# A change to a kernel

A Trainium2 kernel in raw Bass. Each change is traced through the code before it is run; then its result is given, and at the end why.

## The inputs

From the reference program:

~~~python
D_MODEL = 1024
BATCH = 1
SEQ = 512
DEPTH = 2
CHUNK = 64
Q_BLOCK = 128
MLA_HEADS = 8
MLA_NOPE = 64
MLA_ROPE = 32
MLA_V = 64
Q_LORA = 384
KV_LORA = 256
ROPE_THETA = 10000.0
FOX_HEADS = 8
FOX_HEAD_DIM = 64
CONV_CHANNELS = 512
CONV_WIDTH = 31
FFN_HIDDEN = -(-8 * D_MODEL // (3 * 256)) * 256
N_BRANCHES = 3
RMS_EPS = 1e-6
LN_EPS = 1e-5
IN_SIZES = (
    Q_LORA,
    KV_LORA,
    MLA_ROPE,
    FOX_HEADS * FOX_HEAD_DIM,
    FOX_HEADS * FOX_HEAD_DIM,
    FOX_HEADS * FOX_HEAD_DIM,
    FOX_HEADS,
    2 * CONV_CHANNELS,
    N_BRANCHES * D_MODEL,
)
IN_WIDTH = int(sum(IN_SIZES))
IN_SPLITS = [int(v) for v in np.cumsum(IN_SIZES)[:-1]]
kernel_name = "hybrid_mla_fox_conformer_gated"
~~~

The reference program's inputs, by name, type and shape:

~~~text
x: float32 [1, 512, 1024]
positions: int32 [1, 512]
norm_mix_g: float32 [2, 1024]
w_in: float32 [2, 1024, 6312]
b_gate: float32 [2, 3072]
q_norm_g: float32 [2, 384]
w_uq: float32 [2, 384, 768]
kv_norm_g: float32 [2, 256]
w_ukv: float32 [2, 256, 1024]
b_forget: float32 [2, 8]
dw_kernel: float32 [2, 31, 512]
dw_bias: float32 [2, 512]
conv_ln_g: float32 [2, 512]
conv_ln_b: float32 [2, 512]
w_bo_a: float32 [2, 512, 1024]
w_bo_b: float32 [2, 512, 1024]
w_bo_c: float32 [2, 512, 1024]
w_out: float32 [2, 1024, 1024]
norm_ffn_g: float32 [2, 1024]
w_ffn_gate: float32 [2, 1024, 2816]
w_ffn_up: float32 [2, 1024, 2816]
w_ffn_down: float32 [2, 2816, 1024]
final_norm_g: float32 [1024]
~~~

## The kernel

This version passes the check below. Parts that the changes do not touch are left out, as marked.

~~~python
from contextlib import ExitStack, contextmanager
import numpy as np
import concourse.bass as bass
from concourse import mybir
F32 = mybir.dt.float32
F32R = mybir.dt.float32r
BF16 = mybir.dt.bfloat16
I32 = mybir.dt.int32
ALU = mybir.AluOpType
ACT = mybir.ActivationFunctionType
AX_X = mybir.AxisListType.X
P = 128
DEPTH, D, T = 2, 1024, 512
DT = D // P
TT = T // P
Q_LORA, KV_LORA = 384, 256
NOPE, ROPE, VDIM, HEADS = 64, 32, 64, 8
PAIRS = HEADS // 2
CONV, TAPS = 512, 31
CT = CONV // P
FFN = 2816
FT = FFN // P
THETA = 10000.0
RMS_EPS, LN_EPS = 1e-6, 1e-5
MLA_SCALE = (NOPE + ROPE) ** -0.5
FOX_SCALE = NOPE ** -0.5
CHUNK_MASK = 64
MASKED = -1e30
C_Q = 0
C_KV = C_Q + Q_LORA
C_KR = C_KV + KV_LORA
C_QB = C_KR + ROPE
C_KB = C_QB + HEADS * NOPE
C_VB = C_KB + HEADS * NOPE
C_F = C_VB + HEADS * NOPE
C_CONV = C_F + HEADS
C_GATE = C_CONV + 2 * CONV
IN_WIDTH = C_GATE + 3 * D
PARAMS = (("norm_mix_g", 8), ("norm_ffn_g", 8), ("b_gate", 24), ("q_norm_g", 3), ("kv_norm_g", 2), ("dw_bias", 4),
          ("conv_ln_g", 4), ("conv_ln_b", 4))
R_MIX, R_FFN, R_BG, R_Q, R_KV, R_DWB, R_LNG, R_LNB = (sum(n for _, n in PARAMS[:i]) for i in range(8))
ROWS = sum(n for _, n in PARAMS)
G_ROWS = [DEPTH * sum(n for _, n in PARAMS[:i]) + (DT if i else 0) for i in range(8)]
PARAM_ROWS = DEPTH * ROWS + DT
MISC = 2 * ROPE + HEADS
CONV_CH, LAT_CH, UP_CH, QKV_CH, MERGE_CH, OUT_CH, FFN_CH, DOWN_CH = 8, 8, 8, 12, 48, 8, 44, 24
CHUNKS = CONV_CH + LAT_CH + UP_CH + QKV_CH + MERGE_CH + OUT_CH + FFN_CH + DOWN_CH
TILES = 8 + 6 + 14 + 12 + 48 + 8 + 44 + 8
EVENTS = 8 + 8 + 15 + 12 + 48 + 8 + 44 + 24
EVACS = TILES - 8
BANKS = 4
SCORE_BANKS = 3
STEPS = 2 * HEADS * TT
RAW, SPLIT = 4, 2
DOWN_K = (8, 8, 6)
RAW_CREDIT, EVAC_CREDIT, EXP_CREDIT, TURN_CREDIT, O_CREDIT, STD_CREDIT = RAW, BANKS, SCORE_BANKS, 2, 1, 1
CONV_TAPS = (0, 0, 1, 1, 2, 2, 3, 3)
UP_TAPS = (1, 1, 0, 0, 0, 0, 1, 1)
LN_TURNS = 3
PASS2_TURNS = D // P // 2
SWISH = ((), (0, 1, 2), (3,), ())
OC_LOW = ((), (0, 1), (2,), (3,))
FEED = ("v0", "q0", "k0", "v1", "q1", "k1", "v2", "q2", "k2", "v3", "q3", "k3", "g0", "g1", "g2", "g3", "g4", "g5")
FEED_STEPS = (4, 3, 3, 4, 3, 4, 3, 4, 3, 3, 4, 3, 4, 3, 4, 3, 4, 3)
FEED_END = [sum(FEED_STEPS[:n + 1]) - 1 for n in range(len(FEED))]
FEED_UNITS = [u for n in FEED_STEPS for u in {3: (3, 3, 2), 4: (2, 2, 2, 2)}[n]] + [3, 3]
GATES_AHEAD = 3
V_TURN_STEPS = {12: 0, 20: 1, 28: 2, 36: 3}
PASS1 = [(3, c) for c in range(4)] + [(j, c) for j in range(GATES_AHEAD) for c in (2, 3)] + [(j, c) for j in range(4, 8) for c in range(4)]
PASS1_TAPS = [3, 3, 2, 2] + [1] * 6 + [3, 3, 2, 2]
STEP_TAPS = [1 + (g % 3 == 1) if g < 62 else 0 for g in range(64)]
TAP_LIST = [(0, k) for k in range(sum(CONV_TAPS) + sum(UP_TAPS))]
# ... lines 73 to 75 left out
P_AT = (0, P, 3 * P, 6 * P)
FOX_ORDER = ((0, 0, 0), (1, 0, P), (0, 3, 2 * P), (1, 3, 6 * P), (0, 1, 0), (1, 1, 2 * P), (0, 2, 4 * P), (1, 2, 7 * P))
CUM_ROWS = 32 + HEADS
P_T_STEP = 3 * P
P_T_SIZE = 3 * P_T_STEP + T
CHUNK_LIST = (
# ... lines 82 to 92 left out
RING_COUNTS = [16 * sum(c[3] for c in CHUNK_LIST[i::RAW]) for i in range(RAW)]
SQUARES, FEEDS = 5 + CT + 2 * DT, 5 + CT + DT + DT + FT + DT
LAT_AT = {2: (0, 1), 3: (2,), 4: (3, 4)}
LAST = (len(PASS1) + 16 + 8 + FFN // P * 2 + 8) % BANKS
UP_TILES = (2, 2, 1, 1, 2, 2, 0, TT)
UP_EVENTS = (2, 2, 1, 1, 2, 2, 1, TT)
HALVES = [(i + ROPE // 2) % ROPE for i in range(ROPE)]
LAT, CONVS, UP, QKV, MERGE, MERGE2, OUT, FF, DOWN = 0, 8, 16, 24, 36, 68, 84, 92, 136
X_BLOCKS = 4
WARM = (8, 4)
X_TILES = DT // X_BLOCKS
X_COPIES = (4, 5, 3, 2, 6, 7)
X_EARLY = 2
OWN = 1 + 4 + 2 + STEPS + DT + 1 + FT
TWO_PI = 2 * np.pi
ROUND = 1.5 * 2.0 ** 23
PI_PARTS = (6.28125, 4058 / 2.0 ** 21, 3.0199160e-7)
PI_DOWN = 3.1415925
def split_views(kind, size, to, of):
    H = ROPE // 2
    if kind == "misc":
        a = of[:, 0:4 * (ROPE + HEADS)].rearrange("p (k c) -> p k c", k=4)
        b = to[:, 0:4 * MISC].rearrange("p (k c) -> p k c", k=4)
        return [(b[:, :, 0:ROPE], a[:, :, 0:ROPE]), (b[:, :, ROPE:ROPE + H], a[:, :, H:ROPE]),
                (b[:, :, ROPE + H:2 * ROPE], a[:, :, 0:H]), (b[:, :, 2 * ROPE:MISC], a[:, :, ROPE:ROPE + HEADS])]
    return [(to[:, 0:size], of[:, 0:size])]
def step_of(g):
    pair, s = g // 8, g % 8
    return (pair, s // 4, s % 4, P_AT[s % 4]) if pair < PAIRS else (pair, *FOX_ORDER[s])
def score_slot(g):
    return (g + 2) % SCORE_BANKS
def tile_of(t, j):
    return t[:, bass.ds(j, 1), :].rearrange("p a t -> p (a t)")
class Count:
    def __init__(self, start=0):
        self.n, self.dyn = start, 0
    def add(self, by=1):
        self.n += by
        return self.value
    @property
    def value(self):
        return self.dyn + self.n
@contextmanager
def repeat(eng, times, per):
    with eng.Fori(0, times) as i:
        old = [(c, c.n, c.dyn) for c, _ in per]
        for c, by in per:
            if by:
                c.dyn = c.dyn + i * by
        yield i
        for (c, by), (_, n, _) in zip(per, old):
            assert c.n - n == by, f"a turn adds {c.n - n}, not {by} ({[k for k, (q, _) in enumerate(per) if q is c]})"
        for (c, by), (_, n, dyn) in zip(per, old):
            c.n, c.dyn = n + by * times, dyn
def layers(per):
    for l in range(DEPTH):
        old = [c.n for c, _ in per]
        yield l
        for (c, by), n in zip(per, old):
            assert l == DEPTH - 1 or c.n - n == by, f"a layer adds {c.n - n}, not {by}"
def trunk(nc, dram, out):
    KB = 1024
    base = nc.sbuf_base + (-nc.sbuf_base) % 64
    free = [base]
    def at(name, off, shape, dt=F32):
        return nc.alloc_sbuf_tensor_at(name, shape, dt, offset=off)
    def sb(name, shape, dt=F32):
        size = int(np.prod(shape[1:])) * (2 if dt == BF16 else 4)
        t = at(name, free[0], shape, dt)
        free[0] += size + (-size) % 32
        assert free[0] <= nc.sbuf_usable_end, (name, free[0] - nc.sbuf_usable_end)
        return t
# ... lines 165 to 177 left out
    out_g = [at(f"out_g{i}", u_off + 2 * i * KB, [P, T]) for i in range(4)]
    c_off = free[0]
    c_acc = sb("c_acc", [P, CT, T])
    ones = sb("ones", [P, P])
    ident = sb("ident", [P, P])
    ident_b = sb("ident_b", [P, P], BF16)
    mask_b = sb("mask_b", [P, P], BF16)
    params = sb("params", [P, PARAM_ROWS])
    par = sb("par", [P, ROWS + DT])
    dwk = sb("dwk", [P, CT, DEPTH * TAPS])
    dwk_l = sb("dwk_l", [P, CT, TAPS])
    b_f = sb("b_f", [P, DEPTH])
    exp_sink = sb("exp_sink", [P, 1])
    b_l = sb("b_l", [P, 1])
    eps_t = sb("eps_t", [P, 3])
    neg_max = sb("neg_max", [P, 4])
    row_sum = sb("row_sum", [P, 4])
    row_inv = sb("row_inv", [P, 4])
    std_col = sb("std_col", [P, TT])
    rstd_col = sb("rstd_col", [P, TT])
    cum_x = sb("cum_x", [P, T], F32R)
    head_col = sb("head_col", [P, PAIRS])
    r0 = free[0]
    free[0] += 91 * KB
    assert free[0] <= nc.sbuf_usable_end, free[0] - nc.sbuf_usable_end
    q_t = at("q_t", r0, [P, HEADS, T])
    k_t = at("k_t", r0 + 16 * KB, [P, HEADS, T])
    v_n = at("v_n", r0 + 32 * KB, [P, TT, HEADS * VDIM])
    oa_hi = at("oa_hi", r0 + 40 * KB, [P, PAIRS, T], F32R)
    oa_lo = at("oa_lo", r0 + 48 * KB, [P, PAIRS, T], F32R)
    ob_hi = at("ob_hi", r0 + 56 * KB, [P, PAIRS, T], F32R)
    ob_lo = at("ob_lo", r0 + 64 * KB, [P, PAIRS, T], F32R)
    p_b = at("p_b", r0 + 72 * KB, [P, 10 * P])
    p_t = [at(f"p_t{e}", r0 + 77 * KB + 4 * e * P_T_SIZE, [P, TT * P_T_STEP + 3 * P]) for e in range(2)]
    o_raw = at("o_raw", tmp_off + 4 * KB, [P, T])
    c_hi = at("c_hi", r0 + 40 * KB, [P, 5, T], F32R)
    c_lo = at("c_lo", r0 + 50 * KB, [P, 5, T], F32R)
    rstd_q = at("rstd_q", r0 + 60 * KB, [P, T])
    rstd_kv = at("rstd_kv", r0 + 62 * KB, [P, T])
    lat_sq = [at(f"lat_sq{i}", r0 + (64 + 2 * i) * KB, [P, T]) for i in range(2)]
    lat_acc = at("lat_acc", r0 + 68 * KB, [P, T])
    lat_std = at("lat_std", r0 + 70 * KB, [P, T])
    kv_std = at("kv_std", c_off + 2 * KB, [P, T])
    c_raw = at("c_raw", r0 + 72 * KB, [P, 5, T])
    rope_t = at("rope_t", r0 + 72 * KB, [P, 4, T])
    misc_t = at("misc_t", r0 + 82 * KB, [P, T])
    f_sum = at("f_sum", r0 + 88 * KB, [P, T])
    head_of = at("head_of", tmp_off + 6 * KB, [P, PAIRS, P], F32R)
    key_a = at("key_a", r0 + 84 * KB, [P, T])
    key_b = at("key_b", r0 + 86 * KB, [P, T])
# ... lines 228 to 255 left out
    with ExitStack() as ctx:
        bank = [ctx.enter_context(nc.psum_tensor(f"bank{i}", [P, 512], F32)) for i in range(8)]
# ... lines 258 to 260 left out
        def sem(name):
            return ctx.enter_context(nc.semaphore(name))
# ... lines 263 to 267 left out
        evac_act = sem("evac_act")
        rope_put = sem("rope_put")
        rope_turned = sem("rope_turned")
        lat_ready = sem("lat_ready")
        pool_own = sem("pool_own")
# ... lines 273 to 287 left out
        cum_ready = sem("cum_ready")
        cum_zero = sem("cum_zero")
        cum_hi = sem("cum_hi")
        cum_put = sem("cum_put")
        kr_ready = sem("kr_ready")
        kr_put = sem("kr_put")
# ... lines 294 to 296 left out
        mask_put = sem("mask_put")
# ... lines 298 to 301 left out
        turn_done = sem("turn_done")
        turn_out = sem("turn_out")
# ... lines 304 to 340 left out
        def passed(eng):
            eng.sem_inc(wait_held, 1)
        block = ctx.enter_context(nc.Block())
        @block.sync
        def _(sp):
            n = [0]
            freed = Count()
            def load(*parts):
                slot = n[0] % RAW
                sp.wait_ge(lo_done, freed.add())
                passed(sp)
                for to, src in parts:
                    sp.dma_start(to(raw[slot]), src).then_inc(raw_ready[slot], 16)
                n[0] += 1
            def block_of(w, row, k_tiles, col):
                src = w[bass.ds(row, k_tiles * P), bass.ds(col, P)].rearrange("(k p) c -> p k c", p=P)
                load((lambda r: r[:, 0:k_tiles * P].rearrange("p (k c) -> p k c", k=k_tiles), src))
            w_in, w_out, w_gate, w_up, w_down = (dram[k] for k in ("w_in", "w_out", "w_ffn_gate", "w_ffn_up", "w_ffn_down"))
            w_bo = [dram[k] for k in ("w_bo_a", "w_bo_b", "w_bo_c")]
            def x_block(i):
                cols = slice(i * X_TILES * P, (i + 1) * X_TILES * P)
                sp.dma_start(x_rows[:, :, cols], dram["x"][:, cols].rearrange("(t p) c -> p t c", p=P)).then_inc(in_x[i], 16)
            for l in layers([(freed, CHUNKS)]):
# ... lines 364 to 371 left out
                if l == 0:
# ... lines 373 to 377 left out
                    sp.dma_start(dw_rows[0:DEPTH * TAPS, :], dram["dw_kernel"]).then_inc(in_dw, 16)
                    sp.dma_start(pos_i[:], dram["positions"].broadcast_to([P, T])).then_inc(in_pos, 16)
                    with nc.allow_non_contiguous_dma("16 biases"):
                        sp.dma_start(b_f[2 * ROPE:MISC, :], dram["b_forget"].rearrange("l h -> h l")).then_inc(in_bf, 16)
# ... lines 382 to 393 left out
                def heads_of(w, row, k_tiles, width, col, cols, b):
                    parts = []
                    for k in range(k_tiles):
                        src = w[bass.ds(row + k * P, P), 4 * b * width:(4 * b + 4) * width].rearrange("p (h c) -> p h c", c=width)
                        to = lambda r, k=k: r[:, 4 * cols * k:4 * cols * (k + 1)].rearrange("p (h c) -> p h c", h=4)
                        parts.append((to, src[:, :, col:col + cols]))
                    load(*parts)
# ... lines 401 to 409 left out
                for at_n, name in enumerate(FEED[:QKV_CH]):
                    block_of(w_in, row, DT, C_QB + "qkv".index(name[0]) * HEADS * NOPE + int(name[1]) * P)
                for g in range(2 * GATES_AHEAD):
                    block_of(w_in, row, DT, C_GATE + g % 2 * D + g // 2 * P)
# ... lines 414 to 437 left out
            sp.wait_ge(put_done, TT * 16)
        @block.gpsimd
        def _(pool):
            sq, zero, stat = Count(DT), Count(), Count()
            pv, evac, fed, ohi, ol = Count(), Count(EVAC_CREDIT), Count(DT), Count(O_CREDIT), Count(O_CREDIT)
            own, fz, rt = Count(), Count(), Count()
            def clear(acc):
                nc.gpsimd.memset(acc[:], 0.0).then_inc(acc_zero, 1)
                pool.wait_ge(acc_zero, zero.add())
            def add_square(acc, ring, i):
                pool.wait_ge(sq_ready, sq.add())
                nc.gpsimd.tensor_tensor(acc[:], acc[:], ring[i % 2][:], ALU.add).then_inc(sq_added, 1)
                pool.wait_ge(sq_added, sq.value)
            def pair_low(pair):
                hi_out, lo_out = (oa_hi, ob_hi)[pair // PAIRS], (oa_lo, ob_lo)[pair // PAIRS]
                pool.wait_ge(o_hi_done, ohi.add())
                nc.gpsimd.tensor_tensor(lo_out[:, pair % PAIRS, :], o_raw[:], hi_out[:, pair % PAIRS, :].bitcast(F32),
                                        ALU.subtract).then_inc(o_lo_done, 1)
                pool.wait_ge(o_lo_done, ol.add())
                passed(pool)
            for s, credit in ((lo_done, RAW_CREDIT), (evac_done, EVAC_CREDIT), (exp_done, EXP_CREDIT),
                              (turn_out, TURN_CREDIT), (o_hi_done, O_CREDIT), (o_lo_done, O_CREDIT), (std_ready, STD_CREDIT),
                              (sq_ready, DT), (sq_added, DT)):
                pool.sem_inc(s, credit)
            nc.gpsimd.memset(ones[:], 1.0).then_inc(zero_ok, 1)
            nc.gpsimd.memset(eps_t[:, 0:1], RMS_EPS).then_inc(zero_ok, 1)
            nc.gpsimd.memset(eps_t[:, 1:2], LN_EPS).then_inc(zero_ok, 1)
            nc.gpsimd.memset(eps_t[:, 2:3], RMS_EPS / MLA_SCALE ** 2).then_inc(zero_ok, 1)
            nc.gpsimd.memset(u_pad[:, :, 0:TAPS - 1], 0.0).then_inc(zero_ok, 1)
            for l in layers([(sq, SQUARES), (zero, 5), (stat, 6), (pv, HEADS),
                                      (evac, EVACS), (fed, FEEDS), (ohi, HEADS), (ol, HEADS), (own, 2), (fz, 1), (rt, 2)]):
                pool.wait_ge(stat_done, stat.add())
                passed(pool)
# ... lines 471 to 479 left out
                F = slice(2 * ROPE, MISC)
                pool.wait_ge(evac_done, evac.add(6))
                passed(pool)
                nc.gpsimd.tensor_scalar(key_a[F, :], misc_t[F, :], b_l[F, :], 0.0, ALU.add, ALU.min).then_inc(forget_m, 1)
                nc.gpsimd.tensor_scalar(misc_t[F, :], misc_t[F, :], b_l[F, :], None, ALU.add).then_inc(pool_own, 1)
                pool.wait_ge(forget_m, fz.add())
                passed(pool)
                nc.gpsimd.tensor_scalar(f_sum[F, :], key_a[F, :], 2.0, None, ALU.mult).then_inc(pool_own, 1)
                pool.wait_ge(pool_own, own.add(2))
                nc.gpsimd.tensor_tensor(f_sum[F, :], f_sum[F, :], misc_t[F, :], ALU.subtract).then_inc(forget_z, 1)
                pool.wait_ge(forget_z, fz.value)
                M = slice(NOPE + ROPE, NOPE + ROPE + TT)
                if l == 0:
                    pool.wait_ge(trig, 2)
                    pool.wait_ge(const_ok, 3)
                nc.gpsimd.memset(q_t[M, :, :], 0.0).then_inc(mask_zero, 1)
                nc.gpsimd.memset(k_t[M, :, :], 0.0).then_inc(mask_zero, 1)
                pool.wait_ge(mask_zero, 2 * (l + 1))
                half = ones[M, 0:CHUNK_MASK].unsqueeze(1).broadcast_to([TT, HEADS, CHUNK_MASK])
                for b in range(TT):
                    mine = ident[M, NOPE + ROPE + b:NOPE + ROPE + b + 1]
                    first, second = b * P, b * P + CHUNK_MASK
                    nc.gpsimd.tensor_scalar(q_t[M, :, first:first + CHUNK_MASK], half, mine, None, ALU.mult).then_inc(mask_put, 1)
                    nc.gpsimd.tensor_scalar(k_t[M, :, second:second + CHUNK_MASK], half, mine, MASKED, ALU.mult, ALU.mult).then_inc(mask_put, 1)
                pool.wait_ge(mask_put, 2 * TT * (l + 1))
                if l == 0:
                    nc.gpsimd.tensor_scalar(cum_x[:], ident[:].unsqueeze(1).broadcast_to([P, TT, P]), 0.0, None, ALU.mult).then_inc(cum_zero, 1)
                    pool.wait_ge(cum_zero, 1)
                    nc.gpsimd.memset(head_col[:], 0.0).then_inc(cum_zero, 1)
                    pool.wait_ge(cum_zero, 2)
                    for n in range(4):
                        first = 32 * n + n // 2
                        nc.gpsimd.tensor_copy(head_col[32 * n:32 * n + HEADS, :],
                                              ident[32 * n:32 * n + HEADS, first:first + HEADS:2]).then_inc(cum_zero, 1)
                        pool.wait_ge(cum_zero, 3 + n)
                pool.wait_ge(cum_ready, l + 1)
                passed(pool)
                for e in range(2):
                    nc.gpsimd.tensor_copy(cum_x[64 * e:64 * e + HEADS, :], f_sum[F, :]).then_inc(cum_hi, 1)
                    pool.wait_ge(cum_hi, 2 * l + 1 + e)
                nc.gpsimd.tensor_copy(head_of[:], head_col[:].unsqueeze(2).broadcast_to([P, PAIRS, P])).then_inc(cum_put, 1)
                pool.wait_ge(cum_put, 3 * l + 1)
                for e in range(2):
                    nc.gpsimd.tensor_tensor(cum_x[64 * e + 32:64 * e + CUM_ROWS, :], f_sum[F, :], cum_x[64:64 + HEADS, :].bitcast(F32),
                                            ALU.subtract).then_inc(cum_put, 1)
                    pool.wait_ge(cum_put, 3 * l + 2 + e)
                evac.add(CONV_CH + 2)
                for g in range(HEADS):
                    if g % 4 == 0:
                        pool.wait_ge(rope_turned, rt.add())
                    rows = slice(ROPE * (g % 4), ROPE * (g % 4 + 1))
                    nc.gpsimd.tensor_tensor(q_t[NOPE:NOPE + ROPE, g, :], rope_t[rows, g // 4 * 2, :],
                                            rope_t[rows, g // 4 * 2 + 1, :], ALU.add).then_inc(rope_put, 1)
                evac.add(12)
                for pair in range(2 * PAIRS):
                    if pair:
                        pair_low(pair - 1)
                pair_low(2 * PAIRS - 1)
                pool.wait_ge(pv_done, pv.add(HEADS))
                passed(pool)
                clear(ln_acc)
                for j in range(CT):
                    add_square(ln_acc, ln_sq, j)
                stat.add(2)
                pool.wait_ge(feed_lo, fed.add(5 + CT))
                passed(pool)
                clear(x_acc)
                for j in range(DT):
                    add_square(x_acc, x_sq, j)
                pool.wait_ge(stat_done, stat.add())
                passed(pool)
                clear(x_acc)
                for j in range(DT if l < DEPTH - 1 else DT - 1):
                    add_square(x_acc, x_sq, j)
                evac.add(EVACS - 20 - 8)
                fed.add(FEEDS - 5 - CT)
        @block.scalar
        def _(act):
            ev, evac, sqa, stat, own, lr = Count(), Count(EVAC_CREDIT), Count(DT), Count(), Count(), Count()
            mt, olo = Count(), Count(O_CREDIT)
            vt, mx, tn, pv, ohi, fl, kr, yr, fr, ce, co = (Count() for _ in range(11))
            rr = [Count() for _ in range(RAW)]
            def split(i):
                size, kind, _, dmas = CHUNK_LIST[i % CHUNKS]
                slot = i % RAW
                act.wait_ge(raw_ready[slot], rr[slot].add(16 * dmas))
                act.wait_ge(mm_done, ev.add(CHUNK_LIST[(i - 2) % CHUNKS][2]))
                last = None
                for to, of in split_views(kind, size, w_hi[i % SPLIT], raw[slot]):
                    last = nc.scalar.copy(to, of)
                last.then_inc(hi_done, 1)
            def feed(src, gain, hi, sq, i, first=False):
                nc.scalar.activation(hi, src, ACT.Copy, scale=gain).then_inc(feed_hi, 1)
                if not first:
                    act.wait_ge(sq_added, sqa.value - 1)
                    passed(act)
                sqa.add()
                nc.scalar.activation(sq[i % 2][:], src, ACT.Square).then_inc(sq_ready, 1)
            def root(std, size, eps, scale=1.0):
                act.wait_ge(stat_done, stat.add())
                nc.scalar.activation(std[:], stat_bank[:], ACT.Sqrt, scale=1.0 / (size * scale ** 2),
                                     bias=eps_t[:, eps:eps + 1]).then_inc(std_ready, 1)
            def row_squares(first, last):
                for t in range(first, last):
                    nc.scalar.activation(row_sq[:, t, :], x_rows[:, t, :], ACT.Square, accum_out=row_sum[:, t:t + 1]).then_inc(row_done, 1)
            def first_root():
                row_squares(2, TT)
                act.wait_ge(row_done, TT)
                nc.scalar.activation(std_col[:], row_sum[:], ACT.Sqrt, scale=1.0 / D, bias=eps_t[:, 0:1]).then_inc(col_std, 1)
            def first_rstd():
                act.wait_ge(stat_done, stat.add())
                nc.scalar.copy(rstd_x[:], stat_bank[:]).then_inc(std_ready, 1)
            def first_tables():
                act.wait_ge(par_turned, 2)
                nc.scalar.copy(params[:, DEPTH * DT:PARAM_ROWS], o_bank[:, DEPTH * DT:PARAM_ROWS])
                nc.scalar.copy(dwk[:], o_bank[:, P:P + CT * DEPTH * TAPS].rearrange("p (c k) -> p c k", c=CT)).then_inc(par_ok, 1)
            def angle_tables():
                act.wait_ge(angles, 2)
                nc.scalar.activation(cos_t[:], tmp[2][:], ACT.Sin).then_inc(trig, 1)
                nc.scalar.activation(sin_t[:], tmp[3][:], ACT.Sin, scale=const_sb[:, 3 * P + 1:3 * P + 2]).then_inc(trig, 1)
            def exp_table():
                nc.scalar.activation(exp_sink[:], eps_t[:, 0:1], ACT.Exp)
            def attention():
                def turn(g):
                    act.wait_ge(turn_done, tn.add())
                    if g % 8 == 0:
                        if g:
                            act.wait_ge(pv_done, pv.value)
                        pv.add()
                    _, e, q, _ = step_of(g)
                    to = p_t[e][:, q * P:q * P + (q + 1) * P_T_STEP].rearrange("p (k c) -> p k c", c=P_T_STEP)[:, :, 0:P]
                    nc.scalar.copy(to, t_bank[g % 2][:, 0:(q + 1) * P].rearrange("p (k q) -> p k q", q=P)).then_inc(turn_out, 1)
                def pair_out(pair):
                    hi_out = (oa_hi, ob_hi)[pair // PAIRS]
                    act.wait_ge(pv_done, ohi.add())
                    act.wait_ge(o_lo_done, olo.value)
                    olo.add()
                    nc.scalar.copy(o_raw[:], o_bank[:])
                    nc.scalar.copy(hi_out[:, pair % PAIRS, :], o_bank[:]).then_inc(o_hi_done, 1)
                for g in range(STEPS):
                    pair, s = g // 8, g % 8
# ... lines 621 to 652 left out
            def first_split(c):
                act.wait_ge(raw_ready[c], rr[c].add(16))
                nc.scalar.copy(w_hi[c][:], raw[c][:]).then_inc(hi_done, 1)
# ... lines 656 to 669 left out
            for l in layers([(ev, EVENTS), (evac, EVACS), (sqa, SQUARES), (stat, 6), (own, 1), (lr, 5), (mt, EVENTS), (olo, HEADS), (vt, PAIRS),
# ... lines 671 to 673 left out
                for c in range(LAT_CH):
# ... lines 675 to 685 left out
                    if c in (0, 1, 3, 4, 5):
                        act.wait_ge(evac_done, evac.add())
                        act.wait_ge(sq_added, sqa.value - 1)
                        sqa.add()
# ... lines 690 to 698 left out
                for c in range(CONV_CH):
                    split(CONVS + c + 2)
                    evac.add()
                    if c % 2 == 0:
                        act.wait_ge(evac_done, evac.value)
                        nc.scalar.activation(tmp[1][:], tmp[0][:], ACT.Sigmoid).then_inc(sig_done, 1)
                    if c == 1:
# ... lines 706 to 712 left out
                    if 3 <= c < 7:
                        if c == 3:
                            act.wait_ge(kr_ready, kr.add())
                        nc.scalar.copy(k_t[NOPE:NOPE + ROPE, 2 * c - 6:2 * c - 4, :],
                                       key_a[0:ROPE, :].unsqueeze(1).broadcast_to([ROPE, 2, T])).then_inc(kr_put, 1)
                mt.add(LAT_CH + CONV_CH)
                for c in range(UP_CH):
# ... lines 720 to 743 left out
                for m, (j, c) in enumerate(PASS1):
# ... lines 745 to 750 left out
                    if c < 2:
                        act.wait_ge(evac_done, evac.value)
                        nc.scalar.activation(gate[c][:], tmp[c][:], ACT.Sigmoid,
                                             bias=par[:, R_BG + c * DT + j:R_BG + c * DT + j + 1]).then_inc(sig_done, 1)
# ... lines 755 to 775 left out
                def pass2(i, turn=0):
                    for c in range(4):
                        split(MERGE2 + 4 * turn + c + 2)
                        evac.add()
                        e = c // 2
                        if c % 2 == 0:
                            act.wait_ge(evac_done, evac.value)
                            nc.scalar.activation(gate[e][:], tmp[e][:], ACT.Sigmoid,
                                                 bias=par[:, bass.ds(i * 2 + (R_BG + 2 * DT + e), 1)]).then_inc(sig_done, 1)
                        else:
                            act.wait_ge(y_ready, yr.add())
                            nc.scalar.copy(tile_of(y_hi, i * 2 + e), y_sum[e][:]).then_inc(feed_hi, 1)
# ... lines 788 to 790 left out
                with repeat(act, 2, [(ev, 4), (evac, 4), (sqa, 4), *((r, 16) for r in rr)]) as i:
                    for c in range(4):
                        split(OUT + c + 2)
                        act.wait_ge(evac_done, evac.add())
                        j = i * 4 + c
                        feed(tile_of(x_t, j), par[:, bass.ds(j + R_FFN, 1)], tile_of(h_hi, j), x_sq, c)
                def hidden(i, first=False):
                    for c in range(4):
                        split(FF + c + 2)
                        if first and c == 0:
                            root(x_std, D, 0)
                        evac.add()
                        if c % 2 == 0:
                            act.wait_ge(evac_done, evac.value)
                            nc.scalar.activation(tmp[1][:], tmp[0][:], ACT.Sigmoid).then_inc(sig_done, 1)
                        else:
                            act.wait_ge(ff_ready, fr.add())
                            nc.scalar.copy(tile_of(f_hi, i * 2 + c // 2), tmp[2][:]).then_inc(feed_hi, 1)
# ... lines 809 to 811 left out
                for i in range(2):
                    for c in range(12):
# ... lines 814 to 816 left out
                        if c % 3 == 2:
                            act.wait_ge(evac_done, evac.add())
                            j = i * 4 + c // 3
                            if not last:
# ... lines 821 to 837 left out
        def _(dve):
# ... lines 839 to 842 left out
            def mine(ins):
                ins.then_inc(dve_own, 1)
                dve.wait_ge(dve_own, own.add())
            def mine_later(ins):
                ins.then_inc(dve_own, 1)
                own.add()
            def mine_now():
                dve.wait_ge(dve_own, own.value)
            def split(i):
                size, kind = CHUNK_LIST[i % CHUNKS][:2]
                dve.wait_ge(hi_done, hi.add())
                h, last = w_hi[i % SPLIT], None
                for (to, of), (part, _) in zip(split_views(kind, size, w_lo[i % SPLIT], raw[i % RAW]),
                                               split_views(kind, size, h, raw[i % RAW])):
                    last = nc.vector.tensor_tensor(to, of, part.bitcast(F32), ALU.subtract)
                last.then_inc(lo_done, 1)
            tiles = [0]
            def tile_ready():
                dve.wait_ge(mm_done, mm.add())
                tiles[0] += 1
                return (tiles[0] - 1) % BANKS
            def evacuated(ins):
                ins.then_inc(evac_done, 1)
                out_n.add()
            def evacuated_here():
                dve.wait_ge(evac_done, out_n.value)
            def scaled(to, b, by, rows=slice(0, P), scale=None):
                if scale is None:
                    return nc.vector.tensor_tensor(to, s_bank[b][rows, :], by[rows, :], ALU.mult)
                return nc.vector.scalar_tensor_tensor(to, s_bank[b][rows, :], scale, by[rows, :], ALU.mult, ALU.mult)
            def feed_low(src, gain, h, lo):
                dve.wait_ge(feed_hi, fh.add())
                if gain is None:
                    ins = nc.vector.tensor_tensor(lo, src, h.bitcast(F32), ALU.subtract)
                else:
                    ins = nc.vector.scalar_tensor_tensor(lo, src, gain, h.bitcast(F32), ALU.mult, ALU.subtract)
                ins.then_inc(feed_lo, 1)
            def factor(root_t, to):
                dve.wait_ge(std_ready, std.add())
                nc.vector.reciprocal(to[:], root_t[:]).then_inc(rstd_ready, 1)
                dve.wait_ge(rstd_ready, rst.add())
                passed(dve)
            def part_of_factor(n, root_t, to):
                if n == 0:
                    dve.wait_ge(std_ready, std.add())
                part = slice(n * P, (n + 1) * P)
                ins = nc.vector.reciprocal(to[:, part], root_t[:, part])
                if n == 3:
                    ins.then_inc(rstd_ready, 1)
                    dve.wait_ge(rstd_ready, rst.add())
            last_tile = [None]
            def tap(c, k):
                if taps.n % (CT * TAPS):
                    dve.wait_ge(tap_done, taps.value - (last_tile[0] not in (None, c)))
                last_tile[0] = c
                if k == 0:
                    ins = nc.vector.tensor_scalar(c_acc[:, c, :], u_pad[:, c, 0:T], dwk_l[:, c, 0:1],
                                                  par[:, R_DWB + c:R_DWB + c + 1], ALU.mult, ALU.add)
                else:
                    ins = nc.vector.scalar_tensor_tensor(c_acc[:, c, :], u_pad[:, c, k:k + T], dwk_l[:, c, k:k + 1],
                                                         c_acc[:, c, :], ALU.mult, ALU.add)
                ins.then_inc(tap_done, 1)
                taps.add()
            def attention():
                def normalise(g):
                    n = g % 4
                    _, _, q, p_at = step_of(g)
                    dve.wait_ge(exp_done, ex.add())
                    mine(nc.vector.reciprocal(row_inv[:, n:n + 1], row_sum[:, n:n + 1]))
                    p = p_b[:, p_at:p_at + (q + 1) * P]
                    nc.vector.tensor_scalar(p, p, row_inv[:, n:n + 1], None, ALU.mult).then_inc(norm_done, 1)
# ... lines 914 to 951 left out
            def first_split(i):
                dve.wait_ge(hi_done, hi.add())
                nc.vector.tensor_tensor(w_lo[i][:], raw[i][:], w_hi[i][:].bitcast(F32), ALU.subtract).then_inc(lo_done, 1)
            copied = iter(X_COPIES)
            def copy_x():
                j = next(copied)
                nc.vector.tensor_copy(x_t[:, j, :], x_bank[j][:]).then_inc(x_ready, 1)
# ... lines 959 to 967 left out
                def step(ins):
                    ins.then_inc(table_step, 1)
                    dve.wait_ge(table_step, steps.add())
# ... lines 971 to 995 left out
            def first_factor():
                dve.wait_ge(col_std, 1)
                nc.vector.reciprocal(rstd_col[:], std_col[:]).then_inc(rstd_ready, 1)
                dve.wait_ge(rstd_ready, rst.add())
                nc.vector.tensor_tensor(x_diag[:].rearrange("p (t q) -> p t q", t=TT), ident[:].unsqueeze(1).broadcast_to([P, TT, P]),
                                        rstd_col[:].unsqueeze(2).broadcast_to([P, TT, P]), ALU.mult).then_inc(diag_ready, 1)
                for _ in range(2):
                    copy_x()
                split(LAT + 3)
                dve.wait_ge(std_ready, std.add())
            def layer_params(l):
                for (_, rows), g, r in zip(PARAMS, G_ROWS, (R_MIX, R_FFN, R_BG, R_Q, R_KV, R_DWB, R_LNG, R_LNB)):
                    nc.vector.tensor_copy(par[:, r:r + rows], params[:, bass.ds(l * rows + g, rows)])
                nc.vector.tensor_copy(par[:, ROWS:ROWS + DT], params[:, bass.ds(l * DT + DT, DT)])
                nc.vector.tensor_copy(b_l[2 * ROPE:MISC, :], b_f[2 * ROPE:MISC, bass.ds(l, 1)])
                mine(nc.vector.tensor_copy(dwk_l[:], dwk[:, :, bass.ds(l * TAPS, TAPS)]))
            for l in layers([(hi, CHUNKS), (mm, EVENTS), (out_n, EVACS), (own, OWN), (taps, CT * TAPS), (sg, 4 + 24 + 22),
# ... lines 1013 to 1046 left out
                F = slice(2 * ROPE, MISC)
# ... lines 1048 to 1076 left out
                for c in range(UP_CH):
                    if c == 6:
                        mm.add()
                    for m in range(UP_TILES[c]):
# ... lines 1081 to 1086 left out
                        if c < 4:
# ... lines 1088 to 1092 left out
                            passed(dve)
                            nc.vector.stream_shuffle(turned, turned, HALVES).then_inc(rope_turned, 1)
                        else:
                            if m == 1:
# ... lines 1097 to 1221 left out
        def _(pe):
# ... lines 1223 to 1225 left out
            ea = Count()
            def products(bank_t, rows, slot, cols, m, k_tiles, rhs, k0, first, last, fresh, first_x):
                for k in range(k_tiles):
                    if first_x and k in (2, 4):
                        turn_x(k // X_TILES + 1)
                    w = slice(k * cols + m * P, k * cols + m * P + rows)
                    a, b = rhs(k0 + k)
                    if fresh:
                        pe.wait_ge(feed_lo, fl.value + (k0 + k + 1))
                    for p, (wt, x) in enumerate(((w_hi, a), (w_hi, b), (w_lo, a))):
                        ins = nc.tensor.matmul(bank_t[0:rows, :], wt[slot][:, w], x,
                                               start=first and k == 0 and p == 0, stop=last and k == k_tiles - 1 and p == 2)
                return ins
            def chunk(i, rhs, tiles=1, k_tiles=DT, cols=P, k0=0, first=True, last=True, rows=P, fresh=False,
                      bank_free=None, first_x=False):
                pe.wait_ge(lo_done, lo.add())
                for m in range(tiles):
                    if first:
                        if bank_free:
                            bank_free(m)
                        else:
                            pe.wait_ge(evac_done, ev.add())
                        nt[0] += 1
                    products(s_bank[(nt[0] - 1) % BANKS], rows, i % SPLIT, cols, m, k_tiles, rhs, k0, first, last,
                             fresh and m == 0, first_x).then_inc(mm_done, 1)
            h = lambda k: (h_hi[:, k, :], h_lo[:, k, :])
            def statistic(src, n_sq):
                pe.wait_ge(sq_added, sqa.add(n_sq))
                pe.wait_ge(std_ready, std.value)
                nc.tensor.matmul(stat_bank[:], ones[:], src[:], start=True, stop=True).then_inc(stat_done, 1)
                std.add()
            def value_chunk(i, k, bank_free):
                pe.wait_ge(lo_done, lo.add())
                for t in range(TT):
                    if k == 0:
                        bank_free(t)
                        nt[0] += 1
                    q = slice(t * P, (t + 1) * P)
                    a, b = c_hi[:, 3 + k, q], c_lo[:, 3 + k, q]
                    for p, (x, wt) in enumerate(((a, w_hi), (b, w_hi), (a, w_lo))):
                        ins = nc.tensor.matmul(s_bank[(nt[0] - (1 if k == 0 else TT - t)) % BANKS][:], x, wt[i % SPLIT][:, 0:HEADS * VDIM],
                                               start=k == 0 and p == 0, stop=k == 1 and p == 2)
                    if k == 1:
                        ins.then_inc(mm_done, 1)
                if k == 0:
                    ins.then_inc(mm_done, 1)
            def attention(l, rhs):
                fed = ev.value + EVAC_CREDIT
                units = [(n, k) for n in range(len(FEED) + 1) for k in range(DT)]
                def latent_logits(g):
                    _, e, q, _ = step_of(g)
                    head, rows, w = 2 * (g // 8) + e, NOPE + ROPE + TT, (q + 1) * P
                    pe.wait_ge(exp_done, ex.add())
                    nc.tensor.matmul(s_bank[score_slot(g)][:, 0:w], q_t[0:rows, head, q * P:w], k_t[0:rows, head, 0:w],
                                     start=True, stop=True).then_inc(score_done, 1)
                def fox_logits(g):
                    pair, q = g // 8 - PAIRS, step_of(g)[2]
                    if g % 8 == 0:
                        pe.wait_ge(evac_done, fed + FEED.index(f"k{pair}") + 1)
                        pe.wait_ge(cum_put, 3 * (l + 1))
                    ex.add()
                    pe.wait_ge(exp_done, ex.add())
                    w = (q + 1) * P
                    b = [s_bank[score_slot(g + e)] for e in range(2)]
                    for e in range(2):
                        rows = slice(NOPE * e, NOPE * (e + 1))
                        nc.tensor.matmul(b[e][:, 0:w], q_t[rows, 2 * pair, q * P:w], k_t[rows, 2 * pair, 0:w], start=True, stop=True)
                    for e in range(2):
                        rows = slice(64 * e, 64 * e + CUM_ROWS)
                        nc.tensor.matmul(b[e][:, 0:w], head_of[rows, pair, :], cum_x[rows, 0:w], start=False, stop=True, skip_group_check=True)
                    for e in range(2):
                        nc.tensor.matmul(b[e][:, q * P:w], ident_b[:], mask_b[:], start=False, stop=True,
                                         skip_group_check=True).then_inc(score_done, 1)
                def logits(g):
                    if g < STEPS // 2:
                        latent_logits(g)
                    elif g % 2:
                        fox_logits(g - 1)
                def unit():
                    n, k = units.pop(0)
                    bank_t = feed_bank[n % 2] if n < len(FEED) else s_bank[0]
                    if k == 0:
                        pe.wait_ge(lo_done, lo.add())
                        if n == 0:
                            pe.wait_ge(std_ready, std.value)
                        if n == len(FEED):
                            pe.wait_ge(exp_done, ex.value + 1)
                        pe.wait_ge(evac_done, fed + max(n - 1, 0))
                        ev.add()
                    w = slice(k * P, (k + 1) * P)
                    a, b = rhs(k)
                    for p, (wt, x) in enumerate(((w_hi, a), (w_hi, b), (w_lo, a))):
                        ins = nc.tensor.matmul(bank_t[:], wt[(QKV + n) % SPLIT][:, w], x, start=k == 0 and p == 0,
                                               stop=k == DT - 1 and p == 2, skip_group_check=True)
                    if k == DT - 1:
                        ins.then_inc(mm_done, 1)
                def turn(g):
                    _, _, q, p_at = step_of(g)
                    pe.wait_ge(norm_done, nm.add())
                    pe.wait_ge(turn_out, to.value - 1)
                    to.add()
                    for k in range(q + 1):
                        at_k = p_at + k * P
                        ins = nc.tensor.transpose(t_bank[g % 2][:, k * P:(k + 1) * P], p_b[:, at_k:at_k + P], ident[:])
                    ins.then_inc(turn_done, 1)
                def turn_fox_values(v):
                    pe.wait_ge(evac_done, fed + FEED.index(f"v{v}") + 1)
                    pe.wait_ge(o_hi_done, pairs_in.value)
                    vr.add()
                    for t in range(TT):
                        ins = nc.tensor.transpose(o_bank[:, t * P:(t + 1) * P], tmp[v % 2][:, t * P:(t + 1) * P], ident[:])
                    ins.then_inc(vt_done, 1)
                def values(pair, ago):
                    pe.wait_ge(o_hi_done, pairs_in.value)
                    pairs_in.add()
                    pe.wait_ge(v_ready, vr.value)
                    pe.wait_ge(turn_out, to.value - ago)
                    for k in range(TT):
                        for e in range(2):
                            head = 2 * (pair % PAIRS) + e
                            ins = nc.tensor.matmul(o_bank[e * VDIM:(e + 1) * VDIM, k * P:T], v_n[:, k, head * VDIM:(head + 1) * VDIM],
                                                   p_t[e][:, k * (P_T_STEP + P):k * P_T_STEP + T], start=(k == 0), stop=True,
                                                   skip_group_check=True)
                    ins.then_inc(pv_done, 1)
                pe.wait_ge(const_ok, 3)
                pe.wait_ge(evac_done, ev.value + EVAC_CREDIT)
                pe.wait_ge(evac_act, ea.value - 1)
                pe.wait_ge(rope_put, rp.add(HEADS))
                pe.wait_ge(kr_put, krp.add(4))
                pe.wait_ge(mask_put, 2 * TT * (l + 1))
                logits(0)
                nt[0] = 1
# ... lines 1358 to 1370 left out
                while units:
                    unit()
                values(2 * PAIRS - 1, 0)
            def turn_x(i):
                pe.wait_ge(in_x[i], 16)
                for j in range(i * X_TILES, (i + 1) * X_TILES):
                    if j >= 6:
                        pe.wait_ge(x_early, j - 5)
                    for t in range(TT):
                        ins = nc.tensor.transpose(x_bank[j][:, t * P:(t + 1) * P], x_rows[:, t, j * P:(j + 1) * P], ident[:])
                    ins.then_inc(x_turned, 1)
            def turn_params():
                pe.wait_ge(in_par, 16 * len(PARAMS))
                pe.wait_ge(x_ready, 4)
                nc.tensor.transpose(o_bank[:, 0:PARAM_ROWS], par_rows[0:PARAM_ROWS, :], ident[0:PARAM_ROWS, 0:PARAM_ROWS])
                pe.wait_ge(in_dw, 16)
                R = DEPTH * TAPS
                for c in range(CT):
                    ins = nc.tensor.transpose(o_bank[:, P + c * R:P + (c + 1) * R], dw_rows[0:R, c * P:(c + 1) * P], ident[0:R, 0:R])
                ins.then_inc(par_turned, 1)
            def warm(times):
                for _ in range(times):
                    nc.tensor.matmul(s_bank[1][:, 0:P], ones[:], ones[:], start=True, stop=True)
# ... lines 1394 to 1402 left out
            for l in layers([(lo, CHUNKS), (ev, EVACS), (ea, 8), (fl, FEEDS), (sqa, SQUARES), (std, 5), (ex, STEPS),
                                    (nm, STEPS), (to, STEPS), (pairs_in, HEADS), (vr, PAIRS), (rp, HEADS), (krp, 4)]):
                chunk(0, h, fresh=True, first_x=(l == 0))
                fl.add(DT)
# ... lines 1407 to 1432 left out
                def after_dense(t):
                    pe.wait_ge(evac_done, ev.value + (EVAC_CREDIT - 3 + t))
                    ea.add()
                def after_queries(t):
                    pe.wait_ge(evac_act, ea.value - 3 + t)
                    ev.add()
# ... lines 1439 to 1473 left out
                def hidden(first=False):
                    for c in range(4):
                        chunk(FF + c, h, fresh=(first and c == 0))
                        if first and c == 0:
                            fl.add(DT)
                            statistic(x_acc, DT)
# ... lines 1480 to 1483 left out
                def turn_out_tile(j):
                    pe.wait_ge(out_tile, j + 1)
                    if j == 0:
                        pe.wait_ge(std_ready, std.value)
                    if j == 4:
                        pe.wait_ge(out_copied, TT)
                    for t in range(TT):
                        ins = nc.tensor.transpose(bank[TT + t][:, j % 4 * P:(j % 4 + 1) * P], out_g[j % 4][:, t * P:(t + 1) * P], ident[:])
                    ins.then_inc(out_turned, 1)
# ... lines 1493 to 1512 left out
def kernel(**inputs):
# ... lines 1514 to 1537 left out
    for name, a in arrays.items():
        dram[name[3:]] = nc.dram_tensor(name, a.shape, mybir.dt.from_np(a.dtype), kind="ExternalInput").ap()
    out = nc.dram_tensor("out_x", (T, D), F32, kind="ExternalOutput").ap()
# ... lines 1541 to 1544 left out
~~~

## The check

Each version is built for the chip and then run in the instruction-level simulator with its race detector on. The run must end, and the outputs must be finite and agree with the reference within bounds. A version can fail by a data race, a semaphore race, a deadlock, NaN or inf, wrong values, a read of memory that it has not written, or a refusal by the build. The simulator fills memory that was never written with NaN and refuses most reads of bytes that still belong to an earlier tile.

## Change 1, to the kernel above

~~~diff
--- before.py
+++ after.py
@@ -196,7 +196,7 @@
     std_col = sb("std_col", [P, TT])
     rstd_col = sb("rstd_col", [P, TT])
     cum_x = sb("cum_x", [P, T], F32R)
-    head_col = sb("head_col", [P, PAIRS])
+    head_col = sb("head_col", [P, 32])
     r0 = free[0]
     free[0] += 91 * KB
     assert free[0] <= nc.sbuf_usable_end, free[0] - nc.sbuf_usable_end
@@ -501,15 +501,22 @@
                     first, second = b * P, b * P + CHUNK_MASK
                     nc.gpsimd.tensor_scalar(q_t[M, :, first:first + CHUNK_MASK], half, mine, None, ALU.mult).then_inc(mask_put, 1)
                     nc.gpsimd.tensor_scalar(k_t[M, :, second:second + CHUNK_MASK], half, mine, MASKED, ALU.mult, ALU.mult).then_inc(mask_put, 1)
-                pool.wait_ge(mask_put, 2 * TT * (l + 1))
+                evac.add(CONV_CH + 2)
+                for g in range(HEADS):
+                    if g % 4 == 0:
+                        pool.wait_ge(rope_turned, rt.add())
+                    rows = slice(ROPE * (g % 4), ROPE * (g % 4 + 1))
+                    nc.gpsimd.tensor_tensor(q_t[NOPE:NOPE + ROPE, g, :], rope_t[rows, g // 4 * 2, :],
+                                            rope_t[rows, g // 4 * 2 + 1, :], ALU.add).then_inc(rope_put, 1)
+                pool.wait_ge(rope_put, HEADS * (l + 1))
                 if l == 0:
                     nc.gpsimd.tensor_scalar(cum_x[:], ident[:].unsqueeze(1).broadcast_to([P, TT, P]), 0.0, None, ALU.mult).then_inc(cum_zero, 1)
                     pool.wait_ge(cum_zero, 1)
-                    nc.gpsimd.memset(head_col[:], 0.0).then_inc(cum_zero, 1)
+                    nc.gpsimd.memset(head_col[:, 0:PAIRS], 0.0).then_inc(cum_zero, 1)
                     pool.wait_ge(cum_zero, 2)
                     for n in range(4):
                         first = 32 * n + n // 2
-                        nc.gpsimd.tensor_copy(head_col[32 * n:32 * n + HEADS, :],
+                        nc.gpsimd.tensor_copy(head_col[32 * n:32 * n + HEADS, 0:PAIRS],
                                               ident[32 * n:32 * n + HEADS, first:first + HEADS:2]).then_inc(cum_zero, 1)
                         pool.wait_ge(cum_zero, 3 + n)
                 pool.wait_ge(cum_ready, l + 1)
@@ -517,19 +524,12 @@
                 for e in range(2):
                     nc.gpsimd.tensor_copy(cum_x[64 * e:64 * e + HEADS, :], f_sum[F, :]).then_inc(cum_hi, 1)
                     pool.wait_ge(cum_hi, 2 * l + 1 + e)
-                nc.gpsimd.tensor_copy(head_of[:], head_col[:].unsqueeze(2).broadcast_to([P, PAIRS, P])).then_inc(cum_put, 1)
+                nc.gpsimd.tensor_copy(head_of[:], head_col[:, 0:PAIRS].unsqueeze(2).broadcast_to([P, PAIRS, P])).then_inc(cum_put, 1)
                 pool.wait_ge(cum_put, 3 * l + 1)
                 for e in range(2):
                     nc.gpsimd.tensor_tensor(cum_x[64 * e + 32:64 * e + CUM_ROWS, :], f_sum[F, :], cum_x[64:64 + HEADS, :].bitcast(F32),
                                             ALU.subtract).then_inc(cum_put, 1)
                     pool.wait_ge(cum_put, 3 * l + 2 + e)
-                evac.add(CONV_CH + 2)
-                for g in range(HEADS):
-                    if g % 4 == 0:
-                        pool.wait_ge(rope_turned, rt.add())
-                    rows = slice(ROPE * (g % 4), ROPE * (g % 4 + 1))
-                    nc.gpsimd.tensor_tensor(q_t[NOPE:NOPE + ROPE, g, :], rope_t[rows, g // 4 * 2, :],
-                                            rope_t[rows, g // 4 * 2 + 1, :], ALU.add).then_inc(rope_put, 1)
                 evac.add(12)
                 for pair in range(2 * PAIRS):
                     if pair:
~~~

### Trace

1. Hunks in order.
 - `head_col` grows from `[P, PAIRS]` to `[P, 32]`. Only the SBUF layout after it moves.
 - In Pool, `pool.wait_ge(mask_put, 2 * TT * (l + 1))` goes. The rope loop (reads `rope_t`, writes `q_t[64:96]`, increments `rope_put`) comes in there, with `evac.add(CONV_CH + 2)` and a new wait `rope_put >= HEADS * (l + 1)`.
 - The memset and copies of `head_col` take columns `0:PAIRS`.
 - The read into `head_of` takes `0:PAIRS`.
 - The rope loop after the `cum_put` waits goes.

2. Space. `sb` pads to 32 bytes: 16 bytes took 32 before, and 128 bytes take 128 now, so `r0` rises 96 bytes. The sum cannot be formed because allocations are left out (lines 165 to 177). Every tile from `r0` on moves together, and 96 is a multiple of 32, so alignment holds.

3. `head_col` contents. `ident[..., first:first + HEADS:2]` gives 4 columns for rows 32n to 32n+7, and the destination is 8 rows by 4 columns. Columns 4 to 31 are unwritten; is any read? `head_col[:, 0:PAIRS].unsqueeze(2)` reads only 0 to 3. `cum_zero` still reaches 1, 2, then 3 to 6. Closed.

4. Counts. `rt` adds at g = 0 and 4, two per layer as `(rt, 2)` asks. `evac.add(CONV_CH + 2)` is moved bookkeeping; no Pool wait on `evac_done` lies between the old and new places. `rope_put` gains 8 per layer, so its wait is 8, then 16, on Pool's own increments.

5. Removed `mask_put` wait. Who needs the masks? PE has `pe.wait_ge(mask_put, 2 * TT * (l + 1))`, 8 then 16, before `logits(0)`. Mask rows are M = 96 to 99 and the rope writes rows 64 to 95, so the bytes do not overlap. The Trainium skill's GPSIMD page warns that consecutive Pool instructions do not order the cores against each other; nothing following in Pool reads the mask rows, so that warning finds no reader here.

6. Can the earlier wait on `rope_turned` block? DVE increments it after `stream_shuffle` in UP, c < 4. If something ahead of that needs `cum_put` or `cum_hi`, a cycle exists. The printed waits on `cum_put` are in `fox_logits` and Pool only; DVE lines 1048 to 1076 are left out. No printed line forms a cycle.

7. What did the old order guarantee? Pool ran the `f_sum` reads, waited `pool.wait_ge(cum_put, 3 * l + 2 + e)`, then issued the ropes. PE's `pe.wait_ge(rope_put, rp.add(HEADS))` thus implied that all reads of `f_sum` were over. Now `rope_put` reaches 8 before `tensor_copy(cum_x[64 * e:...], f_sum[F, :])` and the two subtracts. Does attention write over `f_sum`?

8. Addresses, relative to `r0`. `f_sum` is 88 to 90 KiB. `P_T_SIZE` = 3*384 + 512 = 1664 elements, 6656 bytes. `p_t[1]` starts at 77 KiB + 6.5 KiB = 83.5 KiB and holds 1920 floats, 7.5 KiB, ending at 91 KiB. So `f_sum` is columns 1152 to 1663 of `p_t[1]`, and Pool reads partitions 64 to 71 of it.

9. Which `turn` reaches these columns? The copy starts at q*128 and writes 128 columns every 384.
 - g = 0: e = 0, so `p_t[0]`, ending at 84.5 KiB; not `f_sum`.
 - g = 6 (e = 1, q = 2): columns 256, 640, 1024 to 1151; just below.
 - g = 7 (e = 1, q = 3): starts 384, 768, 1152, 1536. Blocks 1152 to 1279 and 1536 to 1663 fall in `f_sum`, on all 128 partitions.

10. Is g = 7 ordered after Pool's reads? ACT's copy waits `turn_done` from PE; PE's `turn` waits `norm_done` from DVE; `normalise` waits `exp_done`; `latent_logits` waits `exp_done`, and before the first there are `const_ok`, `evac_done`, `evac_act`, `rope_put`, `kr_put`, `mask_put`. `rope_put` and `mask_put` are incremented by Pool before the `f_sum` reads. `cum_put` is waited for by PE only at `g % 8 == 0` in `fox_logits`, from g = 32. Pool's later `o_lo_done` for pair 0 follows `pv_done`, hence follows the g = 7 copy. ACT lines 621 to 652 and DVE lines 914 to 951 are left out and could hold a wait; none is printed. The write and the reads have no printed order.

11. Other moved overlaps. `rope_t` is 72 to 80 KiB, under `p_b` and `p_t[0]`, but the ropes still precede `rope_put`. `head_of` and `cum_x` are read by PE after `cum_put >= 3 * (l + 1)`. Those close.

12. Forecast. The strongest finding is the lost order between Pool's reads of `f_sum` and ACT's g = 7 copy into `p_t[1]`: a race detector needs only the missing order, though in time Pool may finish first. A deadlock through left-out lines or a space refusal over 96 bytes is weaker. A data race is the likely first failure.

Verdict before the run: it fails with a data race (chance of passing: 15 in 100).

### Result

The version failed with a data race.

~~~text
RaceCondition: Single-core race (core 0)
WRITE(p_t1_101) without proper synchronization with prior op READ(f_sum_115) which is Pool instruction #50, but this WRITE is only synchronized with Pool instructions through #39.
Prior Instruction I-1151 :  PL TensorTensor wait:S[cum_put]>=2 out=[dt.float32r@cum_x_90_set+49152:[[512, 8], [1, 512]]] in=[dt.float32@f_sum_115_set+32768:[[512, 8], [1, 512]], dt.float32@cum_x_90_set+32768:[[512, 8], [1, 512]]] op=AluOpType.subtract  update:S[cum_put]++1
Current Instruction I-1668 : ACT TensorCopy wait:S[turn_done]>=8 out=[dt.float32@p_t1_101_set+384:[[1920, 128], [384, 4], [1, 128]]] in=[dt.float32@bank5_set:[[512, 128], [1, 512]]]  update:S[turn_out]++1
~~~

## Trying a fix

Step 10 found it: the message's Pool #50 is the e = 1 subtract (cum_x partition 96), and `turn_done` >= 8 with offset 384 is the g = 7 copy. A repair needs `cum_put` ordered before it; PE's g = 7 `turn` suffices and keeps the ropes early.

~~~diff
--- before.py
+++ after.py
@@ -1323,4 +1323,6 @@
                     _, _, q, p_at = step_of(g)
                     pe.wait_ge(norm_done, nm.add())
+                    if g == 7:
+                        pe.wait_ge(cum_put, 3 * (l + 1))
                     pe.wait_ge(turn_out, to.value - 1)
                     to.add()
~~~

`cum_put` gains three per layer, so the wait is 3, then 6, and counts both `f_sum` subtracts; the transposes and `turn_done` carry that order to ACT's copy, and later copies follow it. Before the change PE needed these increments even before `logits(0)`, so a deadlock is unlikely. No space is added. The remaining risk is a second lost order in left-out attention lines, which the first race hid. Chance of passing: 88 in 100.

The patched version passed the check.

The run confirms that the wait in PE's g = 7 `turn` removes the race and brings neither a deadlock nor a second fault in the check; the patched version was not run on a chip. It cures the fault and keeps the ropes early. PE holds turn 7's transposes until `cum_put` has reached `3 * (l + 1)`. The same wait in `fox_logits` is redundant if PE's left-out lines 1358 to 1370 issue turn 7 before `fox_logits`.

## Why change 1 failed

The rule that decides the case, from the check's message and the code, is that bytes which another engine overwrites, here under another name, need a semaphore path from the last read to the new write. In the starting kernel the rope adds followed `pool.wait_ge(cum_put, 3 * l + 2 + e)`, so PE's wait on `rope_put` covered the reads of `f_sum` as well. The Trainium skill's overview calls unsynced concurrent access to the same memory a real hazard, so a chip could compute wrong `cum_x` low parts; this was not run.

The trace in hindsight. Steps 7 to 10 decided it, and they hold. Step 8's 6656 bytes and 83.5 KiB and its columns 1152 to 1663 recount correctly, and step 9's four block starts match the write pattern in the message.

Step 10 noted that left-out ACT and DVE lines could hold a wait; the message settles that none orders this pair. Its claim that PE waits for `cum_put` only in `fox_logits` also rested on PE's left-out lines, which the step did not name; the message settles for them too that none orders this pair. Step 6 also rested on left-out DVE lines; the failing run reached ACT's copy for g = 7, and the patched version ran to its end, so the earlier `rope_turned` wait closes no cycle. Step 2's sum could not be formed; the build accepted the 96 bytes. No second fault showed.

To carry over. When a block whose increment another engine waits for is moved earlier in its queue, list every access it used to follow and check whether that one wait also ordered a later access to the same bytes, under whatever name.
